# A change to a kernel

A Trainium2 kernel in raw Bass. Each change is traced through the code before it is run; then its result is given, and at the end why.

## The inputs

From the reference program:

~~~python
D_MODEL = 1024
BATCH = 1
SEQ = 256
DEPTH = 1
HEAD_DIM = 64
N_HEADS_MOBA = 8
N_HEADS_SB = 8
D_MOBA = N_HEADS_MOBA * HEAD_DIM
D_SB = N_HEADS_SB * HEAD_DIM
MOBA_BLOCK = 256
MOBA_TOP_K = 3
Q_CHUNK = 128
ROPE_THETA = 500000.0
ROPE_DIM = HEAD_DIM // 4
D_FF = 2816
FFN_RES = 0.5
EPS = 1e-6
D_IN = 3 * D_MOBA + 3 * D_SB + 2 * D_MODEL
NEG = -1e30
N_HEADS_FOX = 8
N_HEADS_DSA = 8
N_IDX_HEADS = 8
IDX_DIM = 64
TOPK_MAX = 256
Q_BLOCK = 128
N_BUCKETS = 32
MAX_DISTANCE = 128
NEG_INF = -1e30
FOX_W = N_HEADS_FOX * HEAD_DIM
DSA_W = N_HEADS_DSA * HEAD_DIM
IDX_Q_W = N_IDX_HEADS * IDX_DIM
IN_SPLITS = (FOX_W, FOX_W, FOX_W, N_HEADS_FOX,
             DSA_W, HEAD_DIM, HEAD_DIM,
             IDX_Q_W, IDX_DIM, N_IDX_HEADS,
             D_MODEL, D_MODEL)
IN_WIDTH = 3 * FOX_W + N_HEADS_FOX + DSA_W + 2 * HEAD_DIM + IDX_Q_W + IDX_DIM + N_IDX_HEADS + 2 * D_MODEL
_drawn_inputs = setup_inputs
def setup_inputs(seed=0):
    out = dict(first_inputs(seed))
    for name, value in second_inputs(seed + 1).items():
        if name != "x":
            out[name + "_2"] = value
    return out
def setup_inputs(seed=0):
    import zlib
    import numpy as np
    out = dict(_drawn_inputs(seed))
    spreads = {}
    factors = {'b_gate': 8.0,
     'ffn1_norm_2': 4.404,
     'mix_norm_2': 3.404,
     'b_forget_2': 41.151,
     'fox_q_norm_2': 8.0,
     'fox_k_norm_2': 8.0,
     'dsa_q_norm_2': 8.0,
     'dsa_k_norm_2': 8.0,
     'ffn2_norm_2': 7.235,
     'rel_bias_2': 3.108}
    for name, (base, spread) in spreads.items():
        noise = np.random.default_rng([zlib.crc32(name.encode()), seed]).standard_normal(out[name].shape)
        drawn = base * np.exp(spread * noise) if base else spread * noise
        out[name] = __import__('jax').numpy.asarray(drawn.astype(out[name].dtype))
    for name, factor in factors.items():
        out[name] = (out[name] * factor).astype(out[name].dtype)
    return out
~~~

## The kernel

This version passes the check below. Parts that the changes do not touch are left out, as marked.

~~~python
from contextlib import ExitStack
import concourse.bass as bass
from concourse import mybir
F32 = mybir.dt.float32
F32R = mybir.dt.float32r
I32 = mybir.dt.int32
ALU = mybir.AluOpType
ACT = mybir.ActivationFunctionType
AX_X = mybir.AxisListType.X
P = 128
SEQ = 256
DM = 1024
FF = 2816
# ... lines 14 to 16 left out
KC = DM // P
TT = SEQ // P
NB = 512
CH = 256
NCH = FF // CH
EPS = 1e-6
NEG = -1e30
TOPK = min(256, SEQ // 4)
# ... lines 25 to 30 left out
FFN_UNITS = 2 * NCH + NCH
PROJ = 10
MIX_UNITS = 2 * PROJ + 4 + 4
BASE = {}
_n = 0
for _ph, _k in (("F0", FFN_UNITS), ("M0", MIX_UNITS), ("F1", FFN_UNITS),
                ("F2", FFN_UNITS), ("M1", MIX_UNITS), ("F3", FFN_UNITS)):
# ... lines 38 to 44 stand in the diff
NW = 208
def steps_of(phase):
    b = BASE[phase]
    if phase[0] == "F":
        s = [[b + 2 * c, b + 2 * c + 1] for c in range(NCH)]
        d = b + 2 * NCH
        return s + [[u for u in (d + i, d + i + 1) if u < d + NCH] for i in range(0, NCH, 2)]
    return [[b + 2 * j, b + 2 * j + 1] for j in range(MIX_UNITS // 2)]
PHASES = ("F0", "M0", "F1", "F2", "M1", "F3")
STEPS = [(ph, i, us) for ph in PHASES for i, us in enumerate(steps_of(ph))]
def next_units(phase, i):
    n = next(k for k, s in enumerate(STEPS) if s[:2] == (phase, i)) + 1
    return STEPS[n][2] if n < len(STEPS) else []
# ... lines 58 to 61 left out
def items_of(b):
    if b == 0:
# ... lines 64 to 66 left out
        out += [(t, "SB", ("sb", h)) for h, t in enumerate((25, 27, 28, 30, 31, 33, 34, 36))]
# ... lines 68 to 118 left out
LAST_SLOT = 48
INV_FREQ = [500000.0 ** (-k * 2.0 / 16) for k in range(8)]
C_ID, C_CAUSAL, C_PAST, C_ONE, C_LE, C_GE, C_ALL = 0, 128, 512, 896, 1024, 1152, 1280
def build(nc, a, out):
    ctx = ExitStack()
    with ctx:
        def sb(name, shape, dt=F32):
# ... lines 126 to 132 stand in the diff
            raw = [landing.enter_context(nc.sbuf_tensor(f"raw{i}", [P, UNIT], F32))[:] for i in range(RAWS)]
# ... lines 134 to 141 stand in the diff
        small = sb("small", [P, 256])
        hid = ExitStack()
        with hid:
            hT_hi = hid.enter_context(nc.sbuf_tensor("hT_hi", [P, FF // P, SEQ], F32R))
            hT_lo = hid.enter_context(nc.sbuf_tensor("hT_lo", [P, FF // P, SEQ], F32R))
        mix = ctx.enter_context(ExitStack())
        def mb(name, shape, dt=F32):
            return mix.enter_context(nc.sbuf_tensor(name, shape, dt))
        v_a = mb("v_a", [P, TT, HW])
        y = [mb("y_a", [P, TT, HW]), mb("y_b", [P, TT, HW])]
        stat = [mb(f"stat{i}", [P, 4, SEQ], F32R) for i in range(2)]
        twice = [mb(f"twice{i}", [P, 4, SEQ], F32R) for i in range(2)]
        rest = [mb(f"rest{i}", [P, 4, SEQ], F32R) for i in range(2)]
# ... lines 155 to 157 left out
        with split_soft:
            soft_hi, soft_lo = ([split_soft.enter_context(nc.sbuf_tensor(f"{n}{i}", [P, SC], F32R)) for i in range(2)]
# ... lines 160 to 163 left out
        with late:
            v_b = late.enter_context(nc.sbuf_tensor("v_b", [P, TT, HW], F32))
            tri_r = late.enter_context(nc.sbuf_tensor("tri_r", [P, 2 * P], F32R))
            b_row = [late.enter_context(nc.sbuf_tensor(f"b_row{i}", [P, NB], F32)) for i in range(2)]
        yT_hi, yT_lo = [twice[0][:], xT_hi[:, 4:8, :]], [twice[1][:], xT_lo[:, 4:8, :]]
        dk_twice = mb("dk_twice", [P, SEQ], F32R)
        dk_rest = mb("dk_rest", [P, 2, SEQ], F32R)
        dk_rows = mb("dk_rows", [P, TT, 2 * HD])
        ik_twice, ik_rest = twice[1][:, 0, :], rest[1][:, 0:2, :]
        dv = mb("dv", [P, TT, HD])
        index, work = gate[:, 1, DM:DM + SC], gate[:, 0, DM:DM + SC]
        sel = mb("sel", [P, SC])
        toep = mb("toep", [P, NH, SEQ])
# ... lines 177 to 180 left out
        def cum_place(k):
            return (gate[:, 0, 0:2 * SC], gate[:, 1, 0:2 * SC],
# ... lines 183 to 190 left out
        rstd = cols(14)
        pool_cols = gate[:, 1, DM + SC:DM + NB].rearrange("p (k n) -> p k n", n=16)
        newton = [[cols(16) for _ in range(3)], [pool_cols[:, k, :] for k in range(3)]]
        hss, hss_p = cols(16), pool_cols[:, 3, :]
        rowmin = cols(16)
        rowsum = cols(16)
        rowinv = cols(16)
        ifw = cols(16)
        lgf = cols(16)
        lgt = cols(16)
# ... lines 201 to 206 stand in the diff
        posf = ngt
        bfor = cols(8)
        guess = [sb("guess", [P, 16], I32), pool_cols[:, 4, :].bitcast(I32)]
        head_sums, head_means, head_guess, head_tmp = (norm_cols[:, k, :] for k in range(4))
# ... lines 211 to 218 stand in the diff
        lag_rows = gate[0:NH, 1, SC:2 * SC]
        raw_in = [sem(f"raw_in{i}") for i in range(RAWS)]
        hi_done = sem("hi_done")
        lo_done = sem("lo_done")
        unit_used = sem("unit_used")
        tile_done = sem("tile_done")
        first_half = sem("first_half")
# ... lines 226 to 229 left out
        ident_in = sem("ident_in")
        const_in = sem("const_in")
        gain_in = sem("gain_in")
        gained = sem("gained")
        x_turned = sem("x_turned")
        xT_hi_done = sem("xT_hi_done")
        xT_lo_done = sem("xT_lo_done")
        squared = sem("squared")
        rstd_done = sem("rstd_done")
        silu_done = sem("silu_done")
        h_done = sem("h_done")
# ... lines 241 to 246 stand in the diff
        dq_ready = sem("dq_ready")
        selected = sem("selected")
        bias_ready = sem("bias_ready")
        pool_chain = sem("pool_chain")
        scored = sem("scored")
        read_a = sem("read_a")
        qk_hi = sem("qk_hi")
# ... lines 254 to 298 left out
        warm = hT_lo[:, 20:22, :]
        ident = const[:, C_ID:C_ID + P]
        causal = const[:, C_CAUSAL:C_CAUSAL + SC]
        past = const[:, C_PAST:C_PAST + SC]
        ones = const[:, C_ONE:C_ONE + P]
# ... lines 304 to 316 left out
        GAIN_OF = {"F0": 0, "M0": 1, "F1": 2, "Z": 3, "F2": 4, "M1": 5, "F3": 6}
        Q_FFN = [(0, 0), (0, 1), (1, 0), (1, 1)]
        Q_MIX = [(0, 0), (1, 0), (0, 1), (1, 1)]
        PREV = dict(zip(PHASES[1:], PHASES))
        NEXT = dict(zip(PHASES, PHASES[1:]))
        EARLY = {"M0": 1, "F1": 2, "F2": 1, "M1": 1, "F3": 2}
        def quarters(ph):
            return Q_MIX if ph in ("F0", "F1", "F3") else Q_FFN
        def turn_banks(ph):
# ... lines 326 to 335 stand in the diff
                eng.wait_ge(tile_done, TILES[ph] + PROJ + 4 + q // 2 + 1)
            else:
                eng.wait_ge(unit_used, BASE[ph] + MIX_UNITS - 2 + 2 * (q // 2))
        def wait_chunk(eng, ph, j, tt):
            if tt == 0:
                eng.wait_ge(tile_done, TILES[ph] + j + 1)
            else:
                eng.wait_ge(unit_used, BASE[ph] + 2 * j + 2)
        def gate_half(t):
            return t[:].rearrange("p (k n) -> p k n", k=4)[:, :, 0:CH]
        def up_half(t):
            return t[:].rearrange("p (k n) -> p k n", k=4)[:, :, CH:2 * CH]
# ... lines 348 to 350 left out
        def norm_part(k):
            return slice(0, 18) if k == 0 else slice(18, 34)
        def head_bank(it):
            return bank[6 + it.m % 2]
        def rsqrt(eng, link, who, dst, src, n, mean):
            v, y, t = (z[:, 0:n] for z in newton[who])
            y0 = guess[who][:, 0:n]
            link(eng.tensor_scalar(v, src, mean, EPS, ALU.mult, ALU.add))
            link(eng.tensor_scalar(y0, v.bitcast(I32), -0.5, float(0x5F3759DF), ALU.mult, ALU.add))
            link(eng.tensor_scalar(v, v, -0.5, None, ALU.mult))
            y0 = y0.bitcast(F32)
            for k in range(3):
                y1 = dst if k == 2 else y
                link(eng.tensor_tensor(t, y0, y0, ALU.mult))
                link(eng.tensor_tensor(t, t, v, ALU.mult))
                if who != 1:
                    ins = eng.scalar_tensor_tensor(y1, t, 1.5, y0, ALU.add, ALU.mult)
                else:
                    link(eng.tensor_scalar(t, t, 1.5, None, ALU.add))
                    ins = eng.tensor_tensor(y1, t, y0, ALU.mult)
# ... lines 371 to 393 left out
        def _(sp):
# ... lines 395 to 402 left out
            def free(u):
                if u >= RAWS:
                    sp.wait_ge(unit_used, u - RAWS + 1)
# ... lines 406 to 428 left out
            for ph in PHASES:
                u0 = BASE[ph]
# ... lines 431 to 459 left out
            for q, (tt, n) in enumerate(Q_FFN):
                sp.wait_ge(gained, 4 * 7 + q + 1)
                sp.dma_start(out[0, tt * P:(tt + 1) * P, n * NB:(n + 1) * NB],
                             x[:, tt, n * NB:(n + 1) * NB]).then_inc(stored, 16)
            sp.wait_ge(stored, 16 * 4)
        @block.gpsimd
        def _(pool):
# ... lines 467 to 487 left out
            pool.dma_start(const[:, P:], a["consts"][:, P:C_GE]).then_inc(const_in, 16)
            for m in range(1, 7):
# ... lines 490 to 493 left out
                if m == 1:
# ... lines 495 to 499 left out
                    pool.wait_ge(unit_used, BASE["F0"] + FFN_UNITS)
# ... lines 501 to 507 left out
                if m == 5:
                    pool.wait_ge(unit_used, BASE["F2"] + FFN_UNITS)
# ... lines 510 to 529 left out
            for h in range(NH):
                ends = cum_bias(h).rearrange("p (k s) -> p k s", k=3)[:, 0:3:2, :]
                pool.tensor_tensor(ends, ends,
                                   causal[:, 0:P].rearrange("p (o s) -> p o s", o=1).to_broadcast([P, 2, P]),
                                   ALU.add).then_inc(cum_masked, 1)
            pool.wait_ge(evac_act, 24)
            chain = [0]
            def link(ins):
                chain[0] += 1
                ins.then_inc(pool_chain, 1)
                pool.wait_ge(pool_chain, chain[0])
            pool.wait_ge(rows_ready, 6)
            head_norm(pool, link, xg[:, :, 0:HW], NH).then_inc(dq_ready, 1)
            pool.wait_ge(selected, TT)
            dsa = [it for it in HEADS if it.b == 1 and it.what[0] == "dsa"]
            for h in range(NH):
                if h >= 2:
                    pool.wait_ge(read_d, dsa[h - 2].read)
                pool.tensor_tensor(soft[h % 2][:, 0:P], sel[:, 0:P], toep[:, h, P:2 * P], ALU.add)
                pool.tensor_tensor(soft[h % 2][:, P:SC], sel[:, P:SC], toep[:, h, :], ALU.add).then_inc(bias_ready, 1)
        @block.scalar
        def _(act):
            chain = [0]
            def link(ins):
                chain[0] += 1
                ins.then_inc(act_chain, 1)
                act.wait_ge(act_chain, chain[0])
            def split_hi(u):
                n = 4 * NW if u in (NARROW, NARROW + 1) else UNIT
                act.wait_ge(raw_in[u % RAWS], landed(u))
                if u >= SLOTS:
                    act.wait_ge(unit_used, u - SLOTS + 1)
                act.activation(w_hi[u % SLOTS][:, 0:n], raw[u % RAWS][:, 0:n], ACT.Copy).then_inc(hi_done, 1)
            def turned_hi(ph, qs):
                for q in qs:
                    tt, n = quarters(ph)[q]
                    act.wait_ge(x_turned, 4 * PREP_OF[ph] + q + 1)
                    act.activation(xT_hi[:, 4 * n:4 * n + 4, tt * P:(tt + 1) * P],
                                   bank[turn_banks(ph)[q]][:].rearrange("p (k t) -> p k t", k=4),
                                   ACT.Copy).then_inc(xT_hi_done, 1)
            def square(g, after):
                for tt in range(TT):
# ... lines 572 to 574 left out
                    act.activation(gate[:, 0, 0:DM], x[:, tt, :], ACT.Square,
                                   accum_out=ss[:, 2 * g + tt:2 * g + tt + 1]).then_inc(squared, 1)
            def squares(ph):
                g = GAIN_OF[ph]
                if ph == "F2":
                    square(3, (14, 16))
                    square(4, (18, 20))
                elif quarters(ph) == Q_MIX:
# ... lines 583 to 601 stand in the diff
                    act.wait_ge(first_half, 16)
                    act.activation(gate_half(w_hi[0]), gate_half(raw[0]), ACT.Copy).then_inc(first_half_hi, 1)
                    turned_hi(ph, (0, 1))
                    act.wait_ge(raw_in[0], landed(0))
                    act.activation(up_half(w_hi[0]), up_half(raw[0]), ACT.Copy).then_inc(hi_done, 1)
                    split_hi(u0 + 1)
                    turned_hi(ph, (2, 3))
                else:
                    turned_hi(ph, range(4))
                split_hi(u0 + 2)
# ... lines 612 to 631 stand in the diff
                        act.activation(lag_rows, bank[1][0:NH, 0:SC], ACT.Copy).then_inc(vrow_sb, 1)
                    if ph == "F0" and s == NCH + 2:
                        act.wait_ge(ang_done, 1)
                        act.activation(sinr, sinr, ACT.Sin).then_inc(sin_done, 1)
                        act.activation(cosr, cosr, ACT.Sin).then_inc(sin_done, 1)
            def mixer(b):
                ph = ("M0", "M1")[b]
                g = GAIN_OF[ph]
                turned_hi(ph, range(4))
                split_hi(BASE[ph] + 2)
                squares(ph)
                act.preload_act_table_set("natural_log_exp_and_others")
                def r(tt):
                    return rstd[:, 2 * g + tt:2 * g + tt + 1]
                def evac(j):
                    def mv(dst, src, last=False):
                        ins = act.activation(dst, src, ACT.Copy, scale=r(tt))
# ... lines 649 to 652 left out
                    for tt in range(TT):
                        src = bank[2 * (j % 2) + tt]
# ... lines 655 to 661 left out
                        elif j == 1:
# ... lines 663 to 668 left out
                        elif j == 4:
# ... lines 670 to 681 left out
                def sum_rows(it):
                    act.wait_ge(scored, it.i + 1)
                    act.activation(ncum[:, 0:P], bank[4 + it.i % 2][0:NH, 0:P], ACT.Copy, scale=-1.0)
                    act.activation(ncum[:, P:SC], bank[4 + it.i % 2][0:NH, 0:SEQ], ACT.Copy, scale=-1.0).then_inc(read_a, 1)
                def turn(it):
# ... lines 687 to 689 left out
                    if name == "dk":
                        act.activation(dk_twice[:], S[:, 0:SEQ], ACT.Copy, scale=hg[:, 3:4]).then_inc(qk_hi, 1)
                        return
                    if name == "ik":
                        act.activation(ik_twice, S[:, 0:SEQ], ACT.Copy).then_inc(qk_hi, 1)
# ... lines 695 to 739 left out
                def copy_turned(it):
# ... lines 741 to 743 left out
                    act.activation(probT[it.m % 2][:], head_bank(it)[:, 0:SC], ACT.Copy).then_inc(copied, 1)
# ... lines 745 to 759 left out
                def y_turned(it):
                    br, tt = it.what
                    act.wait_ge(scored, it.i + 1)
                    if br == 1:
                        act.wait_ge(unit_used, BASE[ph] + 2 * PROJ)
                    act.activation(yT_hi[br][:, :, tt * P:(tt + 1) * P],
                                   bank[4 + it.i % 2][:].rearrange("p (k t) -> p k t", k=4),
                                   ACT.Copy).then_inc(y_hi, 1)
                for slot in range(LAST_SLOT):
# ... lines 769 to 807 left out
                    if b == 0 and slot == 13:
                        act.wait_ge(tri_in, 16)
                        act.activation(tri_r[:, P:2 * P], ones, ACT.Copy)
                        act.activation(tri_r[:, 0:P], tri_ge, ACT.Copy).then_inc(tri_done, 1)
# ... lines 812 to 823 left out
                for q, (tt, n) in enumerate(Q_MIX):
                    act.wait_ge(m_turned, 4 * b + q + 1)
                    act.activation(xT_hi[:, 4 * n:4 * n + 4, tt * P:(tt + 1) * P],
                                   bank[4 + q][:].rearrange("p (k t) -> p k t", k=4), ACT.Copy).then_inc(mT_hi, 1)
                    if tt == 1:
                        split_hi(next_units(ph, 12)[n])
                for u in next_units(ph, 13):
                    split_hi(u)
            act.preload_act_table_set("silu_and_others")
            for tt in range(TT):
                act.dma_start(x[:, tt, 0:NB], a["x"][0, tt * P:(tt + 1) * P, 0:NB]).then_inc(x_in[0], 16)
            act.dma_start(ident, a["consts"][:, 0:P]).then_inc(ident_in, 16)
            ffn("F0")
            mixer(0)
            ffn("F1")
            ffn("F2")
            mixer(1)
            ffn("F3")
        @block.vector
        def _(dve):
            chain = [0]
            def link(ins):
                chain[0] += 1
                ins.then_inc(dve_chain, 1)
                dve.wait_ge(dve_chain, chain[0])
            def split_lo(u):
                n = 4 * NW if u in (NARROW, NARROW + 1) else UNIT
                dve.wait_ge(hi_done, u + 1)
                r = u % RAWS
                dve.tensor_tensor(w_lo[r][:, 0:n], raw[r][:, 0:n], w_hi[u % SLOTS][:, 0:n], ALU.subtract).then_inc(lo_done, 1)
            def residual(ph, q):
                prev = PREV.get(ph)
                g = 3 if ph == "F2" else GAIN_OF[ph]
                tt, n = quarters(ph)[q]
                c = slice(n * NB, (n + 1) * NB)
# ... lines 859 to 865 stand in the diff
                tt, n = quarters(ph)[q]
                dve.wait_ge(xT_hi_done, 4 * PREP_OF[ph] + q + 1)
                t = slice(tt * P, (tt + 1) * P)
                dve.tensor_tensor(xT_lo[:, 4 * n:4 * n + 4, t],
                                  bank[turn_banks(ph)[q]][:].rearrange("p (k t) -> p k t", k=4),
                                  xT_hi[:, 4 * n:4 * n + 4, t], ALU.subtract).then_inc(xT_lo_done, 1)
            def seam(ph):
# ... lines 873 to 875 left out
                if ph == "F2":
                    link(dve.tensor_tensor(gain_zf, gain[1][:], gain[0][:], ALU.mult))
                if ph == "F0":
                    for h in range(2):
                        if h == 0:
# ... lines 881 to 885 left out
                            dve.tensor_tensor(gate_half(w_lo[0]), gate_half(raw[0]), gate_half(w_hi[0]), ALU.subtract)\
# ... lines 887 to 890 left out
                            dve.tensor_tensor(up_half(w_lo[0]), up_half(raw[0]), up_half(w_hi[0]), ALU.subtract)\
                                .then_inc(lo_done, 1)
                        else:
                            split_lo(1)
# ... lines 895 to 901 left out
            def rms(g):
                dve.wait_ge(squared, 2 * (g + 1))
                rsqrt(dve, link, 0, rstd[:, 2 * g:2 * g + 2], ss[:, 2 * g:2 * g + 2], 2, 1.0 / DM).then_inc(rstd_done, 1)
                dve.wait_ge(rstd_done, g + 1)
            def two_norms():
                r3, r4 = rstd[:, 6:8], rstd[:, 8:10]
                for tt in range(TT):
# ... lines 909 to 911 left out
                link(dve.tensor_scalar(mean_sq, ss[:, 6:8], 1.0 / DM, EPS, ALU.mult, ALU.add))
                link(dve.reciprocal(mean_sq, mean_sq))
                dve.wait_ge(squared, 10)
                link(dve.tensor_tensor(ss[:, 8:10], ss[:, 8:10], mean_sq, ALU.mult))
                rsqrt(dve, link, 0, rstd[:, 6:10], ss[:, 6:10], 4, 1.0 / DM).then_inc(rstd_done, 1)
                dve.wait_ge(rstd_done, 4)
                dve.tensor_tensor(r4, r4, r3, ALU.mult).then_inc(rstd_done, 1)
                dve.wait_ge(rstd_done, 5)
            def scale_x():
# ... lines 921 to 938 stand in the diff
                split_lo(u0 + 2)
                if ph == "F2":
# ... lines 941 to 961 stand in the diff
                    if ph == "F2" and s == NCH + 1:
                        scale_x()
            def angles():
                dve.wait_ge(pos_in, 32)
                dve.wait_ge(freq_set, 1)
                link(dve.tensor_copy(posf, posi))
                for tt in range(TT):
# ... lines 969 to 972 left out
                for part in (-6.28125, -0.0019350051879882812, -3.0199159819567953e-07):
                    link(dve.scalar_tensor_tensor(sinr, cosr, part, sinr, ALU.mult, ALU.add))
                link(dve.tensor_scalar(sinr, sinr, 3.1415925, -3.1415925, ALU.min, ALU.max))
                link(dve.scalar_tensor_tensor(cosr, sinr, -1.0, sinr, ALU.mult, ALU.max))
                dve.tensor_scalar(cosr, cosr, -1.0, 1.5707963267948966, ALU.mult, ALU.add).then_inc(ang_done, 1)
            def mixer(b):
                ph = ("M0", "M1")[b]
                g = GAIN_OF[ph]
                u0 = BASE[ph]
                seam(ph)
                split_lo(u0 + 2)
                rms(g)
                dve.wait_ge(const_in, 16)
                def rotate():
# ... lines 987 to 990 left out
                    for tt in range(TT):
# ... lines 992 to 1000 left out
                        dve.tensor_tensor(x2, t[2], t[3], ALU.add).then_inc(rows_ready, 1)
                def mean_heads(k):
                    c = norm_part(k)
                    rows = head_sums[:, c][:, 0:16].rearrange("p (t h) -> p t h", t=TT)
# ... lines 1005 to 1043 left out
                def log_f():
                    dve.wait_ge(lnf, 1)
                    dve.scalar_tensor_tensor(lgf, lgf, 0.0, lgt, ALU.min, ALU.subtract).then_inc(rows_ready, 1)
                def gate_rows(j):
                    for tt in range(TT):
# ... lines 1049 to 1051 left out
                        dve.scalar_tensor_tensor(gate[:, tt, (j - 6) * NB:(j - 5) * NB], bank[2 * (j % 2) + tt][:],
                                                 rstd[:, 2 * g + tt:2 * g + tt + 1], b_row[j % 2][:],
                                                 ALU.mult, ALU.add).then_inc(evac_dve, 1)
# ... lines 1055 to 1076 left out
                def sb_clamp(it):
# ... lines 1078 to 1083 left out
                    dve.tensor_tensor(s[:], bank[4 + it.i % 2][:, 0:SC], past, ALU.add).then_inc(read_d, 1)
                    dve.wait_ge(read_d, it.read)
                    dve.tensor_scalar(soft[it.m % 2][:], s[:], 30.0, None, ALU.min).then_inc(clamped, 1)
                def sb_keep(it):
# ... lines 1088 to 1093 left out
                    dve.tensor_tensor(lo[:], t[:], hi[:], ALU.subtract).then_inc(kept, 1)
# ... lines 1095 to 1120 left out
                def select(tt):
# ... lines 1122 to 1132 left out
                    dve.tensor_tensor(sel[:, c], sel[:, c], causal[:, c], ALU.add).then_inc(selected, 1)
# ... lines 1134 to 1158 left out
                def y_turned(it):
# ... lines 1160 to 1162 left out
                    dve.tensor_tensor(yT_lo[br][:, :, t], bank[4 + it.i % 2][:].rearrange("p (k t) -> p k t", k=4),
                                      yT_hi[br][:, :, t], ALU.subtract).then_inc(read_d, 1)
                def merge(br, qs=range(4)):
                    for q in qs:
                        tt, n = Q_MIX[q]
                        if tt == 0:
                            dve.wait_ge(tile_done, TILES[ph] + PROJ + 2 * br + n + 1)
                        else:
                            dve.wait_ge(unit_used, BASE[ph] + 20 + 2 * br + n + 1)
# ... lines 1172 to 1181 left out
                for slot in range(LAST_SLOT):
# ... lines 1183 to 1226 left out
                    if slot == 44:
                        merge(0, (2, 3))
                        split_lo(next_units(ph, 10)[1])
# ... lines 1230 to 1235 left out
                def merged_lo(q):
                    tt, n = Q_MIX[q]
                    dve.wait_ge(mT_hi, 4 * b + q + 1)
                    t = slice(tt * P, (tt + 1) * P)
                    dve.tensor_tensor(xT_lo[:, 4 * n:4 * n + 4, t],
                                      bank[4 + q][:].rearrange("p (k t) -> p k t", k=4),
                                      xT_hi[:, 4 * n:4 * n + 4, t], ALU.subtract).then_inc(mT_lo, 1)
                split_lo(u0 + 24)
# ... lines 1244 to 1246 left out
                split_lo(u0 + 25)
                merged_lo(2)
                merged_lo(3)
                split_lo(u0 + 26)
                split_lo(u0 + 27)
                for u in next_units(ph, 13):
                    split_lo(u)
            ffn("F0")
            mixer(0)
            ffn("F1")
            ffn("F2")
            mixer(1)
            ffn("F3")
# ... lines 1260 to 1266 stand in the diff
            def three(dst, st, hi, lo, mhi, mlo, start, stop):
                pe.matmul(dst, st(hi), mhi, start=start, stop=False)
                pe.matmul(dst, st(hi), mlo, start=False, stop=False)
                return pe.matmul(dst, st(lo), mhi, start=False, stop=stop)
            def rows(u, width, k4, col=0, n=NB):
                o = k4 * width + col
                return w_hi[u % SLOTS][:, o:o + n], w_lo[u % RAWS][:, o:o + n]
            def four(u, tt, dst, k0, first, last, n=NB, hi=xT_hi, lo=xT_lo):
                for k4 in range(4):
                    mh, ml = rows(u, n, k4, 0, n)
                    m = three(dst, lambda z, k=k0 + k4: z[:, k, tt * P:(tt + 1) * P], hi, lo, mh, ml,
                              first and k4 == 0, last and k4 == 3)
                return m
            def turn_x(ph, q):
                tt, n = quarters(ph)[q]
                pe.wait_ge(gained, 4 * (3 if ph == "F2" else GAIN_OF[ph]) + q + 1)
                for k in range(4):
                    ins = pe.transpose(bank[turn_banks(ph)[q]][:, k * P:(k + 1) * P],
                                       xg[:, tt, n * NB + k * P:n * NB + (k + 1) * P], ident)
                ins.then_inc(x_turned, 1)
            def warm_up():
                pe.wait_ge(warm_set, 1)
                z = warm.rearrange("p k t -> p (k t)")
                for _ in range(WARM):
                    pe.matmul(bank[7][:], z[:, 0:P], z, start=True, stop=True)
            def first_columns(s):
                c = slice(s * CH, (s + 1) * CH)
                for lo in range(2):
                    for tt in range(TT):
# ... lines 1296 to 1301 left out
                        else:
                            if s == 1 and tt == 1:
                                turn_x("F0", 2)
# ... lines 1305 to 1308 left out
                            else:
                                pe.wait_ge(lo_done, 1)
                        t = slice(tt * P, (tt + 1) * P)
                        for k in range(4):
                            mh, ml = rows(0, NB, k, s * CH, CH)
                            dst = bank[tt][:, c]
                            if lo == 0:
                                m = pe.matmul(dst, xT_hi[:, k, t], mh, start=k == 0 and s == 0, stop=False)
                            else:
                                pe.matmul(dst, xT_hi[:, k, t], ml, start=False, stop=False)
                                m = pe.matmul(dst, xT_lo[:, k, t], mh, start=False, stop=False)
                if s == 1:
                    m.then_inc(unit_used, 1)
            def begin(ph, batch):
                if ph == "F0":
                    warm_up()
                    pe.wait_ge(ident_in, 16)
# ... lines 1326 to 1339 left out
            def chunk_tile(ph, c, hf, tt):
                m = four(BASE[ph] + 2 * c + hf, tt, bank[2 * (c % 2) + tt][:], 4 * hf, hf == 0, hf == 1)
                if tt == 1:
                    m.then_inc(unit_used, 1)
                elif hf == 1:
                    m.then_inc(tile_done, 1)
            def first_chunk(ph, tt, hf):
# ... lines 1347 to 1373 stand in the diff
                        for k in range(2):
                            mh, ml = rows(u, DM, k, n * NB)
                            m = three(acc_bank(ph, tt, n)[:], lambda z: z[:, 2 * d + k, tt * P:(tt + 1) * P],
                                      hT_hi, hT_lo, mh, ml, d == 0 and k == 0, d == NCH - 1 and k == 1)
# ... lines 1378 to 1387 stand in the diff
                ph = ("M0", "M1")[b]
                u0 = BASE[ph]
                if b == 0:
                    pe.wait_ge(const_in, 16)
                    pe.wait_ge(vrow_sb, 1)
                def score_bank(it):
# ... lines 1394 to 1396 left out
                    return bank[4 + it.i % 2]
                def read_sem(was):
                    return read_d if was.reader == "d" else read_a
                def sum_rows(it):
# ... lines 1401 to 1403 left out
                    pe.matmul(S[0:NH, P:SEQ], lgf[:, 0:8], ones, start=True, stop=False)
                    pe.matmul(S[0:NH, P:SEQ], lgf[:, 8:16], tri_le, start=False, stop=True).then_inc(scored, 1)
                def turn(it):
# ... lines 1407 to 1412 left out
                    elif name == "iq":
                        pe.wait_ge(evac_act, 14)
                    elif name == "ik":
                        pe.wait_ge(evac_act, 16)
                    elif name == "dq":
# ... lines 1418 to 1421 left out
                    if name in ("dk", "ik"):
                        rows = dk_rows[:] if name == "dk" else xg[:, :, 640:768]
                        for tt in range(TT):
                            ins = pe.transpose(S[:, tt * P:(tt + 1) * P], rows[:, tt, :], ident)
# ... lines 1426 to 1448 left out
                def scores(it):
# ... lines 1450 to 1452 left out
                    if it.kind == "SB":
# ... lines 1454 to 1456 left out
                        pe.matmul(S[:, SEQ:SC], st[:, P:SEQ], m2[:, P:SEQ], start=False, stop=True).then_inc(scored, 1)
                    else:
# ... lines 1459 to 1461 left out
                        pe.matmul(S[:, P:SC], st[:, P:SEQ], m2, start=False, stop=True).then_inc(scored, 1)
# ... lines 1463 to 1472 left out
                def sb_sum(it):
# ... lines 1474 to 1481 left out
                    pe.matmul(B[:, P:SEQ], one, lo[:, SEQ:SC], start=False, stop=True).then_inc(turned, 1)
                def head(it):
# ... lines 1484 to 1493 left out
                    pe.matmul(O[:, HD:P], w[:, SEQ:SC], v[:, 1, :], start=False, stop=True).then_inc(head_out, 1)
# ... lines 1495 to 1502 left out
                def project(j, hf, tt):
                    u = u0 + 2 * j + hf
                    pe.wait_ge(lo_done, u + 1)
# ... lines 1506 to 1516 left out
                    if tt == 1:
                        m.then_inc(unit_used, 1)
                    elif hf == 1:
                        m.then_inc(tile_done, 1)
                def branch(br, q):
                    n, tt = divmod(q, 2)
                    u = u0 + 20 + 2 * br + n
                    pe.wait_ge(lo_done, u + 1)
# ... lines 1525 to 1531 left out
                    m.then_inc(unit_used if tt else tile_done, 1)
# ... lines 1533 to 1566 left out
                def output(n, hf, tt):
                    u = u0 + 24 + 2 * n + hf
                    pe.wait_ge(lo_done, u + 1)
                    pe.wait_ge(mT_lo, 4 * b + Q_MIX.index((tt, hf)) + 1)
                    m = four(u, tt, bank[2 * n + tt][:], 4 * hf, hf == 0, hf == 1)
                    if tt == 1:
                        m.then_inc(unit_used, 1)
                    elif hf == 1:
                        m.then_inc(tile_done, 1)
# ... lines 1576 to 1633 left out
~~~

## The check

Each version is built for the chip and then run in the instruction-level simulator with its race detector on. The run must end, and the outputs must be finite and agree with the reference within bounds. A version can fail by a data race, a semaphore race, a deadlock, NaN or inf, wrong values, a read of memory that it has not written, or a refusal by the build. The simulator fills memory that was never written with NaN and refuses most reads of bytes that still belong to an earlier tile. The race detector takes semaphore waits and drains, with what follows from them, as order. Queue order serves between TensorE's matmuls and transposes, except in the row-tile case below; on another engine it does not order a compute instruction's write after an earlier compute instruction's read, whatever the distance. It also counts as data races, when nothing orders them, two engines on one PSUM bank and 32-partition quadrant, reads included; two matmuls from different row tiles of one tiling mode into one bank and quadrant; and two Pool instructions in which different Q7 cores both read or both write the same 16 partitions, the cores being counted from each operand's start partition. A wait on an engine's compute instruction covers its earlier compute instructions. Most reads of SBUF or PSUM bytes last written under another tensor's name are refused, padding included.

## Change 1, to the kernel above

~~~diff
--- before.py
+++ after.py
@@ -38,7 +38,8 @@
     BASE[_ph] = _n
     _n += _k
 UNITS = _n
-TILES = {"F0": 0, "M0": 14, "F1": 30, "F2": 44, "M1": 58, "F3": 74}
+TILES = {"F0": 0, "M0": 4, "F1": 20, "F2": 24, "M1": 28, "F3": 44}
+PAIRS = 2 * (NCH - 1)
 FFN_OF = {"F0": 0, "F1": 1, "F2": 2, "F3": 3}
 PREP_OF = {"F0": 0, "M0": 1, "F1": 2, "F2": 3, "M1": 4, "F3": 5}
 NARROW = BASE["M1"] + 2
@@ -126,7 +127,8 @@
             return ctx.enter_context(nc.sbuf_tensor(name, shape, dt))
         def sem(name):
             return ctx.enter_context(nc.semaphore(name))
-        bank = [ctx.enter_context(nc.psum_tensor(f"bank{i}", [P, NB], F32)) for i in range(8)]
+        banks = ctx.enter_context(nc.psum_tensor("banks", [P, 8, NB], F32))
+        bank = [banks[:, i, :] for i in range(8)]
         w_hi = [sb(f"w_hi{i}", [P, UNIT], F32R) for i in range(SLOTS)]
         landing = ExitStack()
         with landing:
@@ -134,8 +136,8 @@
         w_lo = [sb(f"w_lo{i}", [P, UNIT], F32R) for i in range(RAWS)]
         x = sb("x", [P, TT, DM])
         xg = sb("xg", [P, TT, DM])
-        xT_hi = sb("xT_hi", [P, KC, SEQ], F32R)
-        xT_lo = sb("xT_lo", [P, KC, SEQ], F32R)
+        xT = sb("xT", [P, 2, KC, SEQ], F32R)
+        xT_hi, xT_lo = xT[:, 0], xT[:, 1]
         gain = [sb(f"gain{i}", [P, DM]) for i in range(2)]
         gate = sb("gate", [P, TT, 2 * DM])
         const = sb("const", [P, C_GE])
@@ -201,6 +203,7 @@
         m8 = cols(16)
         ngt = cols(2)
         mean_sq = cols(2)
+        half_rstd = mean_sq
         freq = cols(8)
         cosr = cols(16)
         sinr = cols(16)
@@ -211,8 +214,12 @@
         head_squares = gate[:, :, 3 * NB:4 * NB]
         posi = gate[:, 1, 2 * SC:2 * SC + 2].bitcast(I32)
         ki = gate[:, 1, 2 * SC + 2:2 * SC + 18].bitcast(I32)
-        hs = [[gate[:, 1, DM + (2 * i + t) * CH:DM + (2 * i + t + 1) * CH] for t in range(TT)] for i in range(2)]
+        hs = [gate[:, 1, DM + t * CH:DM + (t + 1) * CH] for t in range(TT)]
         gsil = [gate[:, 0, DM + t * CH:DM + (t + 1) * CH] for t in range(TT)]
+        rstd_diag = gate[:, 0, 0:SEQ]
+        rstd_rows = gate[:, 1, DM:DM + SEQ]
+        low_part = gate[:, 0, DM:DM + NB].rearrange("p (a s) -> p a s", a=2)
+        pair_rows = [gate[:, i, DM + NB:2 * DM].rearrange("p (a s) -> p a s", a=2) for i in range(2)]
         onehot = gate[0:32, 1, 0:SC]
         gain_zf = gate[:, 1, 0:DM]
         tri_ge = gate[:, 1, DM:DM + P]
@@ -241,6 +248,17 @@
         h_turned = sem("h_turned")
         hT_hi_done = sem("hT_hi_done")
         hT_lo_done = sem("hT_lo_done")
+        diag_done = sem("diag_done")
+        rows_mm = sem("rows_mm")
+        rows_copied = sem("rows_copied")
+        pair_done = sem("pair_done")
+        low_copied = sem("low_copied")
+        pair_summed = sem("pair_summed")
+        pair_scaled = sem("pair_scaled")
+        pair_silu = sem("pair_silu")
+        pair_h = sem("pair_h")
+        pair_hi = sem("pair_hi")
+        pair_lo = sem("pair_lo")
         evac_act = sem("evac_act")
         evac_dve = sem("evac_dve")
         rows_ready = sem("rows_ready")
@@ -326,10 +344,12 @@
             return [4, 5, 6, 7] if ph in ("F0", "F1", "F3") else [0, 1, 6, 7]
         def acc_bank(ph, tt, n):
             return bank[2 + 2 * tt + n] if ph[0] == "F" else bank[2 * n + tt]
+        def pair_banks(c, p):
+            return (2 if c % 2 else 0) + (2 * p if c % 2 else 6 * p)
         def wait_quarter(eng, ph, q):
             if ph[0] == "F":
                 if q < 3:
-                    eng.wait_ge(tile_done, TILES[ph] + NCH + q + 1)
+                    eng.wait_ge(tile_done, TILES[ph] + 1 + q + 1)
                 else:
                     eng.wait_ge(unit_used, BASE[ph] + FFN_UNITS)
             elif q % 2 == 0:
@@ -583,19 +603,42 @@
                     square(g, (4 * g + 3, 4 * g + 4))
                 else:
                     square(g, (4 * g + 2, 4 * g + 4))
-            def silu(ph, c):
+            def silu(ph):
                 for tt in range(TT):
                     if tt == 0:
-                        act.wait_ge(tile_done, TILES[ph] + c + 1)
+                        act.wait_ge(tile_done, TILES[ph] + 1)
                     else:
-                        act.wait_ge(unit_used, BASE[ph] + 2 * c + 2)
+                        act.wait_ge(unit_used, BASE[ph] + 2)
                     g = GAIN_OF[ph]
-                    act.activation(gsil[tt], bank[2 * (c % 2) + tt][:, 0:CH], ACT.Silu,
+                    act.activation(gsil[tt], bank[tt][:, 0:CH], ACT.Silu,
                                    scale=rstd[:, 2 * g + tt:2 * g + tt + 1]).then_inc(silu_done, 1)
-            def hidden_hi(ph, c):
-                act.wait_ge(h_turned, NCH * FFN_OF[ph] + c + 1)
-                act.activation(hT_hi[:, 2 * c:2 * c + 2, :],
-                               bank[6 + c % 2][:].rearrange("p (k t) -> p k t", k=2), ACT.Copy).then_inc(hT_hi_done, 1)
+            def hidden_hi(ph):
+                act.wait_ge(h_turned, FFN_OF[ph] + 1)
+                act.activation(hT_hi[:, 0:2, :], bank[6].rearrange("p (k t) -> p k t", k=2), ACT.Copy).then_inc(hT_hi_done, 1)
+            def rstd_rows_in(ph):
+                act.wait_ge(rows_mm, FFN_OF[ph] + 1)
+                act.activation(rstd_rows, bank[7][:, 0:SEQ], ACT.Copy).then_inc(rows_copied, 1)
+            def low(ph, c, p):
+                n = PAIRS * FFN_OF[ph] + 2 * (c - 1) + p
+                if p == 0:
+                    act.wait_ge(pair_done, (NCH - 1) * FFN_OF[ph] + c)
+                else:
+                    act.wait_ge(unit_used, BASE[ph] + 2 * c + 2)
+                if n % PAIRS:
+                    act.wait_ge(pair_summed, n)
+                else:
+                    act.wait_ge(h_done, 2 * FFN_OF[ph] + 2)
+                b = pair_banks(c, p)
+                act.activation(low_part, banks[:, b:b + 2, SEQ:NB], ACT.Copy).then_inc(low_copied, 1)
+            def pair_gate(ph, c, p):
+                n = PAIRS * FFN_OF[ph] + 2 * (c - 1) + p
+                act.wait_ge(pair_scaled, n + 1)
+                r = pair_rows[p][:, 0, :]
+                act.activation(r, r, ACT.Silu).then_inc(pair_silu, 1)
+            def pair_round(ph, c, p):
+                n = PAIRS * FFN_OF[ph] + 2 * (c - 1) + p
+                act.wait_ge(pair_h, n + 1)
+                act.activation(hT_hi[:, 2 * c + p, :], pair_rows[p][:, 0, :], ACT.Copy).then_inc(pair_hi, 1)
             def ffn(ph):
                 u0 = BASE[ph]
                 if ph == "F0":
@@ -612,20 +655,24 @@
                 squares(ph)
                 split_hi(u0 + 3)
                 act.wait_ge(rstd_done, GAIN_OF[ph] + 1)
-                for c in range(NCH - 1):
-                    silu(ph, c)
-                    split_hi(u0 + 4 + 2 * c)
-                    hidden_hi(ph, c)
+                silu(ph)
+                split_hi(u0 + 4)
+                hidden_hi(ph)
+                split_hi(u0 + 5)
+                rstd_rows_in(ph)
+                split_hi(u0 + 6)
+                for c in range(1, NCH):
+                    low(ph, c, 0)
+                    pair_gate(ph, c, 0)
+                    low(ph, c, 1)
+                    pair_round(ph, c, 0)
+                    pair_gate(ph, c, 1)
                     split_hi(u0 + 5 + 2 * c)
-                for s in range(NCH, NCH + 6):
-                    us = next_units(ph, s)
-                    if s == NCH:
-                        silu(ph, NCH - 1)
-                    for u in us[:1]:
-                        split_hi(u)
-                    if s == NCH:
-                        hidden_hi(ph, NCH - 1)
-                    for u in us[1:]:
+                    pair_round(ph, c, 1)
+                    if c < NCH - 1:
+                        split_hi(u0 + 6 + 2 * c)
+                for s in range(NCH + 1, NCH + 6):
+                    for u in next_units(ph, s):
                         split_hi(u)
                     if ph == "F0" and s == NCH + 1:
                         act.wait_ge(vrow_mm, 1)
@@ -859,7 +906,8 @@
                 if prev:
                     wait_quarter(dve, prev, q)
                     link(dve.scalar_tensor_tensor(x[:, tt, c], acc_bank(prev, tt, n)[:],
-                                                  1.0 if prev[0] == "M" else 0.5, x[:, tt, c], ALU.mult, ALU.add))
+                                                  1.0 if prev[0] == "M" else half_rstd[:, tt:tt + 1], x[:, tt, c],
+                                                  ALU.mult, ALU.add))
                 w = gain_zf if ph == "F2" else gain[g % 2][:]
                 dve.tensor_tensor(xg[:, tt, c], x[:, tt, c], w[:, c], ALU.mult).then_inc(gained, 1)
             def turned_lo(ph, q):
@@ -921,18 +969,42 @@
                 for tt in range(TT):
                     ins = dve.tensor_scalar(x[:, tt, :], x[:, tt, :], rstd[:, 6 + tt:7 + tt], None, ALU.mult)
                 link(ins)
-            def hidden(ph, c):
+            def hidden(ph):
+                for tt in range(TT):
+                    dve.wait_ge(silu_done, 2 * FFN_OF[ph] + tt + 1)
+                    dve.tensor_tensor(hs[tt], bank[tt][:, CH:2 * CH], gsil[tt], ALU.mult).then_inc(h_done, 1)
+            def hidden_lo(ph):
+                dve.wait_ge(hT_hi_done, FFN_OF[ph] + 1)
+                dve.tensor_tensor(hT_lo[:, 0:2, :], bank[6].rearrange("p (k t) -> p k t", k=2),
+                                  hT_hi[:, 0:2, :], ALU.subtract).then_inc(hT_lo_done, 1)
+            def spread_rstd(ph):
                 g = GAIN_OF[ph]
+                if ph == "F0":
+                    dve.wait_ge(ident_in, 16)
                 for tt in range(TT):
-                    dve.wait_ge(silu_done, 2 * NCH * FFN_OF[ph] + 2 * c + tt + 1)
-                    dve.scalar_tensor_tensor(hs[c % 2][tt], bank[2 * (c % 2) + tt][:, CH:2 * CH],
-                                             rstd[:, 2 * g + tt:2 * g + tt + 1], gsil[tt],
-                                             ALU.mult, ALU.mult).then_inc(h_done, 1)
-            def hidden_lo(ph, c):
-                dve.wait_ge(hT_hi_done, NCH * FFN_OF[ph] + c + 1)
-                k = slice(2 * c, 2 * c + 2)
-                dve.tensor_tensor(hT_lo[:, k, :], bank[6 + c % 2][:].rearrange("p (k t) -> p k t", k=2),
-                                  hT_hi[:, k, :], ALU.subtract).then_inc(hT_lo_done, 1)
+                    dve.tensor_scalar(rstd_diag[:, tt * P:(tt + 1) * P], ident, rstd[:, 2 * g + tt:2 * g + tt + 1],
+                                      None, ALU.mult).then_inc(diag_done, 1)
+                link(dve.tensor_scalar(half_rstd, rstd[:, 2 * g:2 * g + 2], 0.5, None, ALU.mult))
+            def pair_sum(ph, c, p):
+                n = PAIRS * FFN_OF[ph] + 2 * (c - 1) + p
+                dve.wait_ge(low_copied, n + 1)
+                if n % PAIRS == 0:
+                    dve.wait_ge(rows_copied, FFN_OF[ph] + 1)
+                b = pair_banks(c, p)
+                r = pair_rows[p]
+                dve.tensor_tensor(r, banks[:, b:b + 2, 0:SEQ], low_part, ALU.add).then_inc(pair_summed, 1)
+                dve.wait_ge(pair_summed, n + 1)
+                dve.tensor_tensor(r[:, 0, :], r[:, 0, :], rstd_rows, ALU.mult).then_inc(pair_scaled, 1)
+            def pair_hidden(ph, c, p):
+                n = PAIRS * FFN_OF[ph] + 2 * (c - 1) + p
+                dve.wait_ge(pair_silu, n + 1)
+                r = pair_rows[p]
+                dve.tensor_tensor(r[:, 0, :], r[:, 0, :], r[:, 1, :], ALU.mult).then_inc(pair_h, 1)
+            def pair_rest(ph, c, p):
+                n = PAIRS * FFN_OF[ph] + 2 * (c - 1) + p
+                dve.wait_ge(pair_hi, n + 1)
+                k = 2 * c + p
+                dve.tensor_tensor(hT_lo[:, k, :], pair_rows[p][:, 0, :], hT_hi[:, k, :], ALU.subtract).then_inc(pair_lo, 1)
             def ffn(ph):
                 u0 = BASE[ph]
                 seam(ph)
@@ -941,21 +1013,23 @@
                     two_norms()
                 else:
                     rms(GAIN_OF[ph])
+                spread_rstd(ph)
                 split_lo(u0 + 3)
-                for c in range(NCH - 1):
-                    hidden(ph, c)
+                hidden(ph)
+                split_lo(u0 + 4)
+                hidden_lo(ph)
+                split_lo(u0 + 5)
+                for c in range(1, NCH):
+                    pair_sum(ph, c, 0)
+                    pair_hidden(ph, c, 0)
                     split_lo(u0 + 4 + 2 * c)
-                    hidden_lo(ph, c)
+                    pair_rest(ph, c, 0)
+                    pair_sum(ph, c, 1)
+                    pair_hidden(ph, c, 1)
                     split_lo(u0 + 5 + 2 * c)
-                for s in range(NCH, NCH + 6):
-                    us = next_units(ph, s)
-                    if s == NCH:
-                        hidden(ph, NCH - 1)
-                    for u in us[:1]:
-                        split_lo(u)
-                    if s == NCH:
-                        hidden_lo(ph, NCH - 1)
-                    for u in us[1:]:
+                    pair_rest(ph, c, 1)
+                for s in range(NCH + 1, NCH + 6):
+                    for u in next_units(ph, s):
                         split_lo(u)
                     if ph == "F0" and s == NCH + 1:
                         angles()
@@ -1260,7 +1334,7 @@
             for q, (tt, n) in enumerate(Q_FFN):
                 c = slice(n * NB, (n + 1) * NB)
                 wait_quarter(dve, "F3", q)
-                dve.scalar_tensor_tensor(x[:, tt, c], acc_bank("F3", tt, n)[:], 0.5, x[:, tt, c],
+                dve.scalar_tensor_tensor(x[:, tt, c], acc_bank("F3", tt, n)[:], half_rstd[:, tt:tt + 1], x[:, tt, c],
                                          ALU.mult, ALU.add).then_inc(gained, 1)
         @block.tensor
         def _(pe):
@@ -1347,27 +1421,61 @@
                 pe.wait_ge(lo_done, BASE[ph] + hf + 1)
                 pe.wait_ge(xT_lo_done, 4 * PREP_OF[ph] + quarters(ph).index((tt, hf)) + 1)
                 chunk_tile(ph, 0, hf, tt)
-            def chunk(ph, c, hf):
-                pe.wait_ge(lo_done, BASE[ph] + 2 * c + hf + 1)
+            def pair_chunk(ph, c, hf):
+                f = FFN_OF[ph]
+                u = BASE[ph] + 2 * c + hf
+                pe.wait_ge(lo_done, u + 1)
+                for p in range(2):
+                    if hf == 0:
+                        if c >= 3:
+                            pe.wait_ge(pair_summed, PAIRS * f + 2 * (c - 3) + p + 1)
+                        elif c == 2 and p == 0:
+                            pe.wait_ge(h_done, 2 * f + 2)
+                        elif c == 2:
+                            pe.wait_ge(hT_lo_done, f + 1)
+                            pe.wait_ge(rows_copied, f + 1)
+                    for s in range(2):
+                        b = pair_banks(c, p) + s
+                        for k4 in range(4):
+                            k, o = 4 * hf + k4, s * CH + p * P
+                            mh, ml = rows(u, NB, k4, o, P)
+                            both = bank[b].rearrange("p (a s) -> p a s", a=2)
+                            if k < KC - 1:
+                                pe.matmul(both, mh, xT[:, :, k, :], start=k == 0, stop=False)
+                                m = pe.matmul(bank[b][:, 0:SEQ], ml, xT_hi[:, k, :], start=False, stop=False)
+                            else:
+                                pe.matmul(bank[b][:, 0:SEQ], ml, xT_hi[:, k, :], start=False, stop=False)
+                                m = pe.matmul(both, mh, xT[:, :, k, :], start=False, stop=True)
+                    if hf == 1 and p == 0:
+                        m.then_inc(pair_done, 1)
+                m.then_inc(unit_used, 1)
+            def turn_hidden(ph):
+                f = FFN_OF[ph]
                 for tt in range(TT):
-                    chunk_tile(ph, c, hf, tt)
-            def turn_hidden(ph, c):
-                for tt in range(TT):
-                    pe.wait_ge(h_done, 2 * NCH * FFN_OF[ph] + 2 * c + tt + 1)
+                    pe.wait_ge(h_done, 2 * f + tt + 1)
                     for k in range(2):
-                        ins = pe.transpose(bank[6 + c % 2][:, k * SEQ + tt * P:k * SEQ + (tt + 1) * P],
-                                           hs[c % 2][tt][:, k * P:(k + 1) * P], ident)
+                        ins = pe.transpose(bank[6][:, k * SEQ + tt * P:k * SEQ + (tt + 1) * P],
+                                           hs[tt][:, k * P:(k + 1) * P], ident)
                 ins.then_inc(h_turned, 1)
+                pe.wait_ge(diag_done, 2 * f + 2)
+                if f == 0:
+                    pe.wait_ge(const_in, 16)
+                pe.matmul(bank[7][:, 0:SEQ], ones, rstd_diag, start=True, stop=True).then_inc(rows_mm, 1)
             def ffn(ph):
                 begin(ph, lambda tt, hf: first_chunk(ph, tt, hf))
-                for c in range(NCH - 1):
-                    chunk(ph, 1 + c, 0)
-                    turn_hidden(ph, c)
-                    chunk(ph, 1 + c, 1)
+                for c in range(1, NCH):
+                    pair_chunk(ph, c, 0)
+                    if c == 1:
+                        turn_hidden(ph)
+                    pair_chunk(ph, c, 1)
                 for d in range(NCH):
                     u = BASE[ph] + 2 * NCH + d
                     pe.wait_ge(lo_done, u + 1)
-                    pe.wait_ge(hT_lo_done, NCH * FFN_OF[ph] + d + 1)
+                    if d == 0:
+                        pe.wait_ge(hT_lo_done, FFN_OF[ph] + 1)
+                        pe.wait_ge(pair_summed, PAIRS * FFN_OF[ph] + PAIRS - 2)
+                    else:
+                        pe.wait_ge(pair_lo, PAIRS * FFN_OF[ph] + 2 * d)
                     for q, (tt, n) in enumerate(Q_FFN):
                         if d == NCH - 1 and q == 3 and ph in NEXT:
                             turn_x(NEXT[ph], 0)
@@ -1378,10 +1486,9 @@
                         if d == NCH - 1 and q < 3:
                             m.then_inc(tile_done, 1)
                     m.then_inc(unit_used, 1)
-                    if d == 0:
-                        turn_hidden(ph, NCH - 1)
                     if ph == "F0" and d == 1:
                         pe.wait_ge(table_in, 32)
+                        pe.wait_ge(pair_summed, PAIRS - 1)
                         pe.matmul(bank[1][0:NH, 0:SC], lgt[0:32, 0:NH], onehot, start=True, stop=True)\
                             .then_inc(vrow_mm, 1)
             def mixer(b):
~~~

### Trace

1. Hunks in order.
- TILES is renumbered; PAIRS = 2*(11-1) = 20.
- The eight PSUM tensors become one `banks` [P, 8, 512], with `bank[i]` its views. xT_hi and xT_lo become views of `xT`.
- `half_rstd` aliases mean_sq. hs shrinks to one pair. rstd_diag, rstd_rows, low_part and pair_rows are laid in gate.
- Eleven semaphores are added; `pair_banks` is added; wait_quarter's offset goes from NCH to 1.
- ACT, DVE and PE: chunk 0 keeps the token-major path without rstd on the up half. Chunks 1 to 10 are computed feature-major. The residual multiplies by half_rstd.
- PE adds a ones matmul on bank 7, and the bank-1 table matmul gets a wait.

2. Counts. tile_done per FFN is chunk 0 (tt 0, hf 1) plus three for d = 10, so 4; a mixer has 10+4+2 = 16. This gives 0, 4, 20, 24, 28, 44, equal to the new table. wait_quarter q=0 waits TILES+2, the first accumulator tile after chunk 0. unit_used still gets one per unit: `m.then_inc(unit_used, 1)` ends each pair_chunk, for 20, plus 2 for chunk 0 and 11 for d.

3. Is the arithmetic preserved? The old h was silu(r·g)·(r·u), then 0.5 on the output. In chunk 0, h is silu(r·g)·u. In the pairs only `r[:, 0, :]` is multiplied by rstd_rows, then Silu, then times `r[:, 1, :]`. Each token's factor r returns as `half_rstd[:, tt:tt + 1]` on an accumulator whose partitions are tokens. For F2, rstd[:, 8:10] holds r4·r3 after `dve.wait_ge(rstd_done, 5)`, as the old hidden used. The residual factor matches.

4. rstd_rows: diag[k, t] is ident times rstd of that token, and ones transposed times it puts rstd[t] on every partition. It is an fp32 matmul of `ones` and gate. `ones` lies in const[:, P:], waited for by `pe.wait_ge(const_in, 16)` at f = 0. Pool lines ahead of that DMA are left out; nothing printed makes it depend on F0's later work.

5. Pair matmul, c=1, hf=0, p=0, s=0: stationary mh is [128, 128] at k4*512 + s*256 + p*128. The moving operand xT[:, :, k, :] is 2×256 = 512 columns, one bank. start at k=0 covers the whole bank, so both halves begin clean; ml·x_hi then adds to the first half. At k=7, ml goes first and `both` carries stop. Halves 0:256 and 256:512 sum to the three products. Gate is in bank b and up in b+1, as pair_sum's `banks[:, b:b + 2, 0:SEQ]` expects. hT index 2c+p runs 2 to 21, and chunk 0 fills 0 and 1.

6. Banks: odd c use 2,3 and 4,5; even c use 0,1 and 6,7.
- c=1 has no wait. Banks 2 to 5 were read earlier by residual, turned_hi or turned_lo; first_chunk waits on all four xT_lo_done quarters, the last issued after those reads. That closes it for F1, F2 and F3; F0's column path is partly unseen.
- c=2, p=0 waits h_done 2f+2 (silu is before h). p=1 waits hT_lo_done and rows_copied, which free banks 6 and 7.
- c=3, p=0 waits pair_summed 1, and c=10, p=1 waits 16. Each is the sum of c-2 for the same p, and ACT's low read precedes that sum through low_copied.
- d=0 waits pair_summed 18, so c=9 has left banks 2 to 5.
- The F0 table matmul into bank 1 waits 19, so c=10, p=0 has left it. turn_x of the next phase writes bank 0 after pair_lo 20.

ACT and DVE never share a bank in one interval: DVE waits low_copied n+1 for its own pair, and ACT's next low waits pair_summed.

7. SBUF reuse.
- low_part is gsil's bytes: `act.wait_ge(h_done, 2 * FFN_OF[ph] + 2)` at n%20=0, later pair_summed n.
- rstd_rows is hs[0]'s bytes: rows_mm follows the transposes on PE, and matmuls complete in order, so its wait covers their reads.
- rstd_diag lies in the Square scratch; rms waits squared first. The next Square is on ACT, which has already waited for rows_mm.
- pair_rows[0] at gate[:, 0, 1536:2048] is new to the FFN. head_squares uses it in the mixer, after unit_used of d=10, which needed pair_lo 20.

Does DVE overwrite r while pair_rest still reads it? Between pair_rest(1,0) and pair_sum(2,0) stands pair_sum(1,1) with its own wait on pair_summed 2, which covers the earlier DVE read. For p=1, pair_sum(2,0)'s wait on 3 does so. pair_round's read is covered by pair_hi.

half_rstd versus two_norms: F2's seam reads F1's value before mean_sq is rewritten, and links order it; spread_rstd then writes it again.

8. Split order. ACT: 3, 4, 5, 6, then c=1 gives 7, 8; c=9 gives 23, 24; c=10 gives 25. Then steps 12 to 16 give 26 to 32 and the next phase's 0 and 1. DVE: 3, 4, 5, then 6, 7 up to 24, 25, then the same. Both are monotone, so hi_done u+1 means unit u.

9. Deadlock? SLOTS and RAWS are not printed, so even a depth of 2 is tried. split_hi(6) would need unit 4 (c=2, hf 0), which waits h_done, hT_lo_done and rows_copied, all issued earlier. split_hi(8) would need unit 6 (c=3), which waits pair_summed 2, already summed by then. split_hi(24) would need d=0, which waits 18, before pair_sum(10,0). In c=1, DVE split_lo(7) needs ACT's split after pair_gate(1,1), which needs only pair_scaled. pair_round(1,1) needs pair_h, issued before split_lo(7). turn_hidden between c=1's halves needs silu, hidden and the diagonals, none of which need unit 3 used. No cycle appears.

10. Legality. Each DVE instruction has at most one PSUM input. The two-bank reads by ACT and DVE are strided within a partition from dim 0, and the Trainium skill permits one instruction to read several PSUM banks. F32R outputs are written by ACT and DVE as before. GpSimd touches none of it. SBUF adds no allocation.

11. Weighing: counts, banks and reuse all close. The riskiest access is pair_chunk's first write at c=2 into banks 6 and 7, closed by `pe.wait_ge(hT_lo_done, f + 1)` and `pe.wait_ge(rows_copied, f + 1)`. The residue is in unseen lines (early gate uses in F0, Pool's start). The forecast is a pass.

Verdict before the run: it passes the check (chance of passing: 82 in 100).

### Result

The version passed the check. It also gave the right result on a Trainium2 chip.

## Why change 1 passed

A near version failed with a data race:

~~~text
PsumBankConflict: PSUM bank conflict (core 0): PE WRITE(banks) and the earlier Activation READ(banks) both use PSUM bank 4, partitions 0-31, and nothing orders them: the earlier instruction is Activation instruction #88 and engine PE is only synchronized with Activation instructions through #87.
Prior Instruction I-998 : ACT Activation wait:S[pair_summed]>=17 out=[dt.float32@gate_set+1024:[[4096, 128], [1, 512]]] in=[dt.float32@banks_set+2304:[[4096, 128], [512, 2], [1, 256]], 0, 1, 0] func=ActivationFunctionType.Copy  update:S[low_copied]++1
[cut]
~~~

From that version to this one:

~~~diff
--- before.py
+++ after.py
@@ -1474,4 +1474,5 @@
                     if d == 0:
                         pe.wait_ge(hT_lo_done, FFN_OF[ph] + 1)
+                        pe.wait_ge(pair_summed, PAIRS * FFN_OF[ph] + PAIRS - 2)
                     else:
                         pe.wait_ge(pair_lo, PAIRS * FFN_OF[ph] + 2 * d)
~~~

The easiest place to break is the bank hand-over at `d == 0`: the down projection's accumulators, banks 2 to 5, were last read by pair c=9. `pe.wait_ge(pair_summed, PAIRS * FFN_OF[ph] + PAIRS - 2)` keeps it right. In F0 it waits for 18, the sum of c=9, p=1 (n=17). That sum waits for `low_copied` 18, so both engines' reads of banks 4 and 5 are done.

The near version lacks exactly this line. Its message names an Activation read at element offset 2304 = 4*512+256, waiting for `pair_summed` 17: this is `low` for c=9, p=1. The PE write is likely the d=0 tile with tt=1, n=0, since `acc_bank` gives bank 4; the message prints no PE instruction.

The other waits do not cover that read. Unit 22's `lo_done` comes from `split_lo(u0 + 4 + 2 * c)` at c=9, issued before `pair_sum(ph, c, 1)`. The c=10 pair waits reach only 16. `hT_lo_done` concerns chunk 0.

The rule comes from the message and the stated check, and the PSUM page warns of the same collision: two engines on one bank and quadrant need an order. The near version on a chip: not run.

The trace in hindsight. The forecast was right. Step 6 decided it: "d=0 waits pair_summed 18, so c=9 has left banks 2 to 5" is the very line the near version lacks, and the recount gives n=17 for c=9, p=1. Step 11 ranked c=2's first write to banks 6 and 7 as riskiest, whereas the near version's failure was at d=0. Step 6's F0 column path, step 4's Pool start and step 9's ring depths rested on left-out lines; the passing run settles these doubts for the simulator, and the chip run gave the right result.

To carry over. When pipelined work borrows PSUM banks that a later accumulation starts in, find the last reader of each bank and check that the first matmul's waits reach that reader's count; a wait for operands may stop just short of it.
